# A change to a kernel

A Trainium2 kernel in raw Bass. Each change is traced through the code before it is run; then its result is given, and at the end why.

## The inputs

From the reference program:

~~~python
D_MODEL = 1024
BATCH = 1
SEQ = 128
DEPTH = 2
DEC_BATCH = 1
DEC_SEQ = 512
PAST_LEN = 256
GRID_W = 64
N_EVEN = (DEPTH + 1) // 2
N_ODD = DEPTH // 2
MIX_W = D_MODEL
HALF_W = MIX_W // 2
H_A = 4
DV_A = HALF_W // H_A
DK_A = DV_A // 2
GATE_RANK = 16
GLA_TAU = 16.0
GLA_CHUNK = 64
HD_B = 128
H_B = HALF_W // HD_B
KV_B = H_B // 2
HY_W = HALF_W
FILT_EMB = 33
FILT_BANDS = (FILT_EMB - 1) // 2
FILT_HID = 64
HY_MIN_DECAY = math.log(1e-2) / 1.5
HY_MAX_DECAY = math.log(1e-2) / 0.3
H_D = 4
V_D = HALF_W // H_D
NOPE_D = V_D
ROPE_D = NOPE_D // 2
Q_RANK = D_MODEL // 4
KV_RANK = D_MODEL // 8
FFN_H = -(-8 * D_MODEL // (3 * 256)) * 256
ROPE_THETA = 10000.0
Q_BLOCK = 128
EPS = 1e-6
EVEN_SIZES = [H_A * DK_A, H_A * DK_A, H_A * DV_A, H_A * DV_A, GATE_RANK, GATE_RANK, H_B * HD_B, KV_B * HD_B, KV_B * HD_B]
EVEN_SPLITS = [int(s) for s in np.cumsum(EVEN_SIZES)[:-1]]
IN_EVEN = sum(EVEN_SIZES)
ODD_SIZES = [3 * HY_W, Q_RANK, KV_RANK, ROPE_D]
IN_ODD = sum(ODD_SIZES)
~~~

The reference program's inputs, by name, type and shape:

~~~text
x_prompt: float32 [1, 128, 1024]
x_sample: float32 [1, 512, 1024]
state_gla_fwd: float32 [1, 1, 4, 64, 128]
state_gla_bwd: float32 [1, 1, 4, 64, 128]
cache_gqa_k: float32 [1, 1, 256, 2, 128]
cache_gqa_v: float32 [1, 1, 256, 2, 128]
cache_mla_ckv: float32 [1, 1, 256, 128]
cache_mla_kpe: float32 [1, 1, 256, 64]
c: float32 [1, 1024]
c_ctx: float32 [1024]
w_mod: float32 [2, 1024, 6144]
b_mod: float32 [2, 6144]
w_in_even: float32 [1, 1024, 2592]
w_gla_gate_f: float32 [1, 16, 256]
b_gla_gate_f: float32 [1, 256]
w_gla_gate_b: float32 [1, 16, 256]
b_gla_gate_b: float32 [1, 256]
g_gla_norm: float32 [1, 128]
g_gqa_q: float32 [1, 128]
g_gqa_k: float32 [1, 128]
w_out_even: float32 [1, 1024, 1024]
w_in_odd: float32 [1, 1024, 1984]
w_hy_conv: float32 [1, 3, 1536]
b_hy_conv: float32 [1, 1536]
hy_skip: float32 [1, 512]
w_filt1: float32 [1, 33, 64]
b_filt1: float32 [1, 64]
filt_freq: float32 [1, 64]
w_filt2: float32 [1, 64, 64]
b_filt2: float32 [1, 64]
w_filt3: float32 [1, 64, 1024]
g_mla_q: float32 [1, 256]
w_mla_qb: float32 [1, 256, 768]
g_mla_kv: float32 [1, 128]
w_mla_kvb: float32 [1, 128, 1024]
w_out_odd: float32 [1, 1024, 1024]
w_ffn_in: float32 [2, 1024, 5632]
w_ffn_out: float32 [2, 2816, 1024]
g_final: float32 [1024]
~~~

## The kernel

This version passes the check below. Parts that the changes do not touch are left out, as marked.

~~~python
from contextlib import ExitStack
import math
import numpy as np
import concourse.bass as bass
from concourse import mybir
F32 = mybir.dt.float32
F32R = mybir.dt.float32r
I8 = mybir.dt.int8
ACT = mybir.ActivationFunctionType
ALU = mybir.AluOpType
AX = mybir.AxisListType
P = 128
D = 1024
KD = D // P
LS, LP = 512, 128
T = LS + LP
TT = T // P
T1 = 384
T2 = T - T1
TS = T + 2
PAST = 256
NKEY = PAST + T
H_A, DK, DV = 4, 64, 128
HP = H_A // 2
H_B, KV_B, HD = 4, 2, 128
# ... lines 26 to 29 left out
HY = 512
EPS = 1e-6
TAU = 16.0
GRID_W = 64
FILT_EMB = 33
LEVELS = (64, 32, 16, 8, 4, 2, 1)
NPASS = len(LEVELS) + 1
PAIRS = ((0, 2), (2, 4), (4, 5))
IN_EVEN = 2592
IN_ODD = 1984
NMOD = 24
# ... lines 41 to 46 stand in the diff
    c = {}
    c["c_ident"] = np.eye(P, dtype=f)
    k = np.arange(P)
# ... lines 50 to 54 left out
    def rope(dim, reps):
        n = dim // 4
        row = (np.arange(LS) // GRID_W).astype(f)
        col = (np.arange(LS) % GRID_W).astype(f)
# ... lines 59 to 72 left out
    half = LS // 2
# ... lines 74 to 102 left out
N_EVEN_U = 11
def build_program(nc, i_, o_):
    ctx = ExitStack()
    with ctx:
        def sem(name):
            return ctx.enter_context(nc.semaphore(name))
        sb_at = {}
        place = [(nc.sbuf_base + 31) // 32 * 32]
        def sb(name, shape, dt=F32, at=None):
            size = int(np.prod(shape[1:])) * (1 if dt == I8 else 4)
            if at is None:
                at = place[0]
                place[0] = (at + size + 31) // 32 * 32
                assert place[0] <= nc.sbuf_usable_end, (name, place[0])
            sb_at[name] = at
            return nc.alloc_sbuf_tensor_at(name, shape, dt, offset=at)
# ... lines 119 to 122 left out
        ident = sb("ident", [P, P])
# ... lines 124 to 128 left out
        modrow = sb("modrow", [P, 256])
        rstd = sb("rstd", [P, 1, T])
# ... lines 131 to 137 left out
        hbuf = sb("hbuf", [P, 4, T], at=sb_at["sq"])
        perm = sb("perm", [P, 2, P])
        work_at = place[0]
        raw = [sb(f"raw{s}", [P, 2048]) for s in range(2)]
        whi = [sb(f"whi{s}", [P, 2048], F32R) for s in range(2)]
        wlo = [sb(f"wlo{s}", [P, 2048], F32R) for s in range(2)]
        modw = [sb(f"modw{s}", [P, 2048]) for s in range(2)]
        phase_at = place[0]
        phase_end = nc.sbuf_usable_end
        def area(start, end):
            pos = [start]
            def take(name, shape, dt=F32):
                at = pos[0]
                t = sb(name, shape, dt, at=at)
                pos[0] = (at + int(np.prod(shape[1:])) * (1 if dt == I8 else 4) + 31) // 32 * 32
                assert pos[0] <= end, (name, pos[0] - end)
                return t
            return take
        ta = area(phase_at, phase_end)
# ... lines 157 to 159 left out
        hhi, hlo = tokens(hin_a)
# ... lines 161 to 163 left out
        ta = area(phase_at, phase_end)
        xin = ta("xin", [P, TT, D])
        vrow = ta("vrow", [P, P])
        brow = ta("brow", [P, P])
        ta = area(phase_at + 12 * 4 * HY, phase_end)
        dft = ta("dft", [P, LS // P, LS])
# ... lines 170 to 187 stand in the diff
        ta = area(phase_at, phase_end)
        qa = ta("qa", [P, HP, T])
        ka = ta("ka", [P, HP, T])
# ... lines 191 to 196 left out
        wgate = sb("wgate", [32, 2, 256], at=sb_at["vg"] + 3072)
        scanm = ta("scanm", [P, HP, T])
        ta = area(work_at, phase_at)
        masks = ta("masks", [P, NPASS, P], I8)
# ... lines 201 to 207 left out
        lvl_q = [dd[:, 0], dd[:, 1], qs[:, 0]]
        lvl_k = [mm_[:, 0], mm_[:, 1], qs[:, 1]]
        sct_heads = sct[:, :, :, :].rearrange("p c (g a) t -> p a (c g) t", a=2)
# ... lines 211 to 215 left out
        ta = area(sb_at["qs"], phase_at)
# ... lines 217 to 223 left out
        ta = area(prob_at, phase_at)
        prob = ta("prob", [P, 2, PAST + LS])
        probt = ta("probt", [P, 2, (PAST + LS) // P, P])
        orow = ta("orow", [P, 2, P])
        amax = ta("amax", [P, 20])
# ... lines 229 to 234 stand in the diff
        gp = sb("gp", [P, 2, HY], at=phase_end // 32 * 32 - 4096)
        UW = 644
        CW = UW - 3
        ta = area(hh_at, sb_at["ident"])
# ... lines 239 to 241 left out
        ta = area(b_end, phase_end // 32 * 32 - 8192)
# ... lines 243 to 249 left out
        ta = area(work_at, sb_at["modw0"])
# ... lines 251 to 255 left out
        ta = area(hh_at, sb_at["cq"])
# ... lines 257 to 266 left out
        ta = area(work_at, prob_at)
# ... lines 268 to 273 left out
        ua = ctx.enter_context(nc.psum_tensor("ua", [P, 3, 512], F32))
        ub = ctx.enter_context(nc.psum_tensor("ub", [P, 3, 512], F32))
        pm = ctx.enter_context(nc.psum_tensor("pm", [P, 512], F32))
        pt = ctx.enter_context(nc.psum_tensor("pt", [P, 512], F32))
        sets = [ua, ub]
        banks = [ua[:, 0], ua[:, 1], ua[:, 2], ub[:, 0], ub[:, 1], ub[:, 2], pm[:, :], pt[:, :]]
        s_x = [sem(f"x_loaded{t}") for t in range(TT)]
# ... lines 281 to 287 left out
        xt_t = sem("x_transposed")
        xt_c = sem("x_copied")
        sq_ready = sem("square_ready")
# ... lines 291 to 297 stand in the diff
        w_raw = [sem(f"weights_loaded{s}") for s in range(2)]
        w_up = [sem(f"up_weights_loaded{s}") for s in range(2)]
        w_hi = sem("weights_high_ready")
        w_lo = sem("weights_rest_ready")
        unit_done = sem("unit_multiplied")
        unit_free = [sem(f"unit_evacuated{s}") for s in range(2)]
        m_w = [sem(f"mod_weights_loaded{s}") for s in range(2)]
        m_first = [sem(f"first_mod_weights_loaded{m}") for m in range(5)] + m_w + [sem("last_first_mod_weights_loaded")]
        m_mm = sem("mod_multiplied")
        m_row = sem("mod_rows_copied")
        m_t = sem("mod_transposed")
        m_red = sem("mod_reduced")
        dve_step = sem("dve_step")
        act_step = sem("act_step")
        mask_ld = sem("masks_loaded")
# ... lines 313 to 318 left out
        lvl_d = sem("level_differences")
        lvl_e = sem("level_exponentials")
        lvl_m = sem("level_products")
        sc_mm = sem("scores_multiplied")
        sc_cp = sem("scores_copied")
# ... lines 324 to 372 left out
        f_dec = sem("filter_decay")
        f_pr = sem("filter_projected")
        f_fr = sem("filter_products")
        f_ok = sem("filters_ready")
        g_mm = sem("filter_spectrum_multiplied")
        g_ev = sem("filter_spectrum_copied")
# ... lines 379 to 429 left out
        JOBS = [(h, b) for h in range(4) for b in range(4)] + [(h, 4) for h in range(4)]
        def pairs(eng, n, body, peel_first=False):
            first = 0
            if peel_first:
                body(0, False)
                first = 1
            with eng.Fori(first, n // 2 - 1) as i:
                body(i, False)
# ... lines 438 to 444 stand in the diff
        block = bctx.enter_context(nc.Block())
        def wcols(w, c0, n, kt=KD):
            return w[:, c0:c0 + n].rearrange("(k p) n -> p k n", p=P)
        EVEN_COLS = [(1536, 128), (0, 256), (256, 256), (512, 256), (768, 256), (1024, 256), (1280, 256),
# ... lines 449 to 451 left out
        @block.sync
        def _(sp):
            sp.dma_start(ident[:, :], i_["c_ident"]).then_inc(s_vec, 16)
# ... lines 455 to 460 stand in the diff
            sp.dma_start(dft[:, :, :], i_["c_dft"].rearrange("(t p) f -> p t f", p=P)).then_inc(s_const, 16)
            sp.dma_start(dftp[:, :], i_["c_dft_p"]).then_inc(s_const, 16)
# ... lines 463 to 466 left out
            def mod_load(layer, m, s, wait=True):
                if wait:
                    sp.wait_ge(m_mm, 24 * layer + m - 1)
                src = i_["w_mod"][layer, :, bass.ds(m * 256, 256)].rearrange("(k p) n -> p k n", p=P)
                sp.dma_start(modw[s][:, :].rearrange("p (k n) -> p k n", k=KD), src).then_inc(m_w[s], 16)
            def w_load(u, s, src, kt, n, wait=True):
                if wait:
                    sp.wait_ge(w_lo, u - 1)
                sp.dma_start(raw[s][:, 0:kt * n].rearrange("p (k n) -> p k n", k=kt), src).then_inc(w_raw[s], 16)
            for n, (c0, w) in enumerate(EVEN_COLS):
                if n == 1:
                    sp.wait_ge(m_mm, MOD_FIRST)
                w_load(n, n % 2, wcols(i_["w_in_even"][0], c0, w), KD, w, n >= 2)
                for m in mods_in(n):
                    mod_load(0, m, m % 2)
# ... lines 482 to 494 stand in the diff
                    dst = o_[2 + d][0, 0].rearrange("(g a) k v -> a k g v", a=2)[a]
                    sp.dma_start(dst, stp[64 * a:64 * a + 64, d]).then_inc(out_st, 16)
# ... lines 497 to 507 left out
            def ring_load(u0, hf, s, src, kt, n):
                sp.wait_ge(w_lo, u0 - 1)
                sp.dma_start(raw[s][:, 0:kt * n].rearrange("p (k n) -> p k n", k=kt), src).then_inc(w_raw[s], 16)
            def out_loads(u0, w, kt, with_mod=False):
                def body(i, last):
                    for j in range(2):
                        src = w[:, bass.ds(i * 256 + j * P, P)].rearrange("(k p) n -> p k n", p=P)
# ... lines 515 to 519 left out
            def ffn_loads(layer, u0, with_mod):
                t0 = 0
                for gn in GROUPS:
                    def body(i, last):
                        for j in range(2):
# ... lines 525 to 528 left out
                            sp.dma_start(raw[s][:, D:2 * D].rearrange("p (k n) -> p k n", k=KD), up).then_inc(w_up[s], 16)
# ... lines 530 to 584 left out
        def _(pool):
# ... lines 586 to 594 left out
            n_step = [0]
            def after(ins):
# ... lines 597 to 608 stand in the diff
                    pool.wait_ge(sc_mm, 3 * (r - 2))
                blocks = HP * T // (2 * h)
# ... lines 611 to 616 stand in the diff
                        edge = h - 1 if d == 0 else h
                        ins = pool.tensor_tensor(
                            dst.rearrange("p g (b t) -> p (g b) t", t=2 * h)[:, :, e * h:e * h + h],
# ... lines 620 to 630 stand in the diff
                v = cum[:, d].rearrange("p g (c t) -> p (g c) t", t=P)
                e = P - 1 if d == 0 else 0
                pool.tensor_tensor(dd[:, d].rearrange("p g (c t) -> p (g c) t", t=P), v,
                                   v[:, :, e:e + 1].to_broadcast([P, HP * TT, P]), ALU.subtract).then_inc(st_d, 1)
            pool.wait_ge(unit_done, U_ODD)
# ... lines 636 to 639 left out
            for g, fold, flip in ((gcos, gfold[:, 0], False), (gsin, gfold[:, 1], True)):
                for i, (e, o) in enumerate(((0, 1), (2, 3))):
                    a, b = (g[:, o], g[:, e]) if flip else (g[:, e], g[:, o])
                    pool.tensor_tensor(fold if i == 0 else g[:, 1], a, b, ALU.subtract)
                    pool.tensor_tensor(g[:, e], g[:, e], g[:, o], ALU.add).then_inc(g_ok, 1)
# ... lines 645 to 652 left out
            pool.tensor_tensor(specp[:, 1], tp4[:, 2], tp4[:, 3], ALU.add).then_inc(yp_ok, 1)
# ... lines 654 to 660 left out
        def _(pe):
            pe.wait_ge(s_vec, 16 * 18)
            pe.transpose(pt[:, 0:P], vrow[:, :], ident[:, :])
            pe.transpose(pt[:, P:2 * P], brow[:, :], ident[:, :]).then_inc(vec_t, 1)
            def filter_layer(n):
# ... lines 666 to 670 left out
                w, src = (wf1, zf) if n == 0 else (wf2, farg)
                pe.matmul(pm[0:64, 0:LS], w[:, :], src[:, 0:LS], start=True, stop=True)
                pe.matmul(pt[0:64, 0:LP], w[:, :], src[:, LS:T], start=True, stop=True).then_inc(f_mm, 1)
            def filter_project(t):
                if t >= 2:
                    pe.wait_ge(f_fr, t - 1)
# ... lines 677 to 680 left out
            def filter_spectrum(n):
                if n >= 6:
                    pe.wait_ge(g_ev, n - 5)
                b = banks[n % 6]
                if n < 8:
                    kind, i, odd = n // 4, n // 2 % 2, n % 2
                    cols = slice(kind * 256 + i * P, kind * 256 + i * P + P)
                    for t in (2 * odd, 2 * odd + 1):
                        ins = pe.matmul(b, dft[:, t, cols], (hsum, hdif)[kind][:, t], start=t % 2 == 0, stop=t % 2 == 1)
# ... lines 690 to 696 stand in the diff
                for kk in range(2):
# ... lines 698 to 704 stand in the diff
                if not first:
                    pe.wait_ge(m_red, n)
                for b in range(2):
                    ins = pe.transpose(pt[:, b * P:(b + 1) * P], modrow[:, b * P:(b + 1) * P], ident[:, :])
                ins.then_inc(m_t, 1)
            def norm_sum(q):
                pe.wait_ge(ssq_added, KD * (q + 1))
                pe.matmul(pm[:, 0:T1], ones[:, :], ssq[:, 0:T1], start=True, stop=True)
                pe.matmul(pt[:, 0:T2], ones[:, :], ssq[:, T1:T], start=True, stop=True).then_inc(ssq_sum, 1)
            def first_mm(n):
# ... lines 715 to 717 left out
                if n >= 2:
                    pe.wait_ge(m_red, n - 1)
# ... lines 720 to 724 left out
                ins.then_inc(m_mm, 1)
            def first_tr(n):
                pe.wait_ge(m_row, n + 1)
# ... lines 728 to 730 left out
                ins.then_inc(m_t, 1)
            filter_layer(0)
            for k in range(KD):
                if k >= 2:
                    pe.wait_ge(xt_c, k - 1)
                for t in range(TT):
                    if k == 0:
                        pe.wait_ge(s_x[t], 16)
# ... lines 739 to 770 left out
            def unit(u, s, kt, n, xh, xl, ready=None, turned=False, middle=None, lead=0):
# ... lines 772 to 776 left out
                if turned:
                    for t in range(TT):
# ... lines 779 to 781 left out
                        tok = slice(t * P, (t + 1) * P)
# ... lines 783 to 785 left out
                else:
                    for j in range(n // P):
                        if middle and j == 1:
                            middle()
                        for k in range(kt):
                            if ready and j == 0:
                                pe.wait_ge(ready[0], ready[1] + k + 1)
                            cols = slice(j * P, (j + 1) * P)
                            ins = weight_tile(s, j, wh[:, k, cols], wl[:, k, cols], xh, xl, k, kt, lead)
                ins.then_inc(unit_done, 1)
            def gate_mult(n):
# ... lines 797 to 799 left out
                else:
                    pe.wait_ge(unit_free[0], 1)
                    pe.wait_ge(rs_ready, 1)
# ... lines 803 to 805 left out
            for n, (c0, w) in enumerate(EVEN_COLS):
# ... lines 807 to 816 left out
                if n < 2:
                    pe.wait_ge(g_ev, 9 + n)
                if mods:
                    if n == MOD_AT:
                        pe.wait_ge(gate_x, 4)
                    else:
                        mod_tr(mods[0] - 1)
                    mod_mm_at(mods[0], (mods[0] - MOD_FIRST) // 2 + 1, 0)
# ... lines 825 to 834 stand in the diff
                else:
                    pe.wait_ge(q2_ok, 1)
# ... lines 837 to 853 stand in the diff
                pe.wait_ge(st_q, 2 * d + 2)
                for c in range(TT):
                    if n >= 8:
                        pe.wait_ge(ks_c, n - 7)
                    for g in range(HP):
                        ins = pe.transpose(banks[n % 8][:, g * P:(g + 1) * P],
                                           dd[:, d, g, c * P:(c + 1) * P], ident[:, :])
# ... lines 861 to 905 left out
            for n in range(6):
                src = qg[:, n, 0:LS] if n < H_B else kg[:, n - H_B, PAST:PAST + LS]
# ... lines 908 to 974 left out
            def out_units(u0, kt, xh, xl, ready=None, with_mod=False):
                def body(i, last):
# ... lines 977 to 979 left out
                    for j in range(2):
                        first = isinstance(i, int) and i == 0 and j == 0
# ... lines 982 to 1058 left out
            for n in range(8):
# ... lines 1060 to 1062 left out
                cols = slice(kind * 256 + i * P, kind * 256 + i * P + P)
# ... lines 1064 to 1137 left out
        def _(act):
# ... lines 1139 to 1148 left out
            def vec(name, src, rows):
                r = VEC[name]
                act.dma_start(vrow[r:r + rows, 0:src.shape[-1]], src).then_inc(s_vec, 16)
# ... lines 1152 to 1164 left out
            act.dma_start(zf[:, :], i_["c_z"]).then_inc(f_ld, 16)
            act.dma_start(wf2[:, :], f("w_filt2")).then_inc(f_ld, 16)
            act.dma_start(wf3[:, :], f("w_filt3")).then_inc(f_ld, 16)
            act.dma_start(delta[:, :], i_["c_delta"].to_broadcast([P, HY])).then_inc(f_ld, 16)
            act.dma_start(negt[:, :], i_["c_negt"]).then_inc(f_ld, 16)
# ... lines 1170 to 1176 left out
            def square(q, n):
                if KD * q + n >= 2:
                    act.wait_ge(ssq_added, KD * q + n - 1)
                act.activation(sq[:, n % 2], x[:, n], ACT.Square, scale=D ** -0.5).then_inc(sq_ready, 1)
# ... lines 1181 to 1222 stand in the diff
                if n == MOD_AT:
                    act.wait_ge(gate_x, 4)
                    flat = lambda t: t[:, :, :, :].rearrange("p a g t -> p (a g t)")
                    after(act.activation(flat(lgb), flat(lga), ACT.Abs))
                    after(act.activation(flat(lgb), flat(lgb), ACT.Exp, scale=-1.0))
                    act.activation(flat(lgb), flat(lgb), ACT.Ln, bias=1.0).then_inc(gate_l, 1)
                if n == Z_U:
                    act.wait_ge(unit_done, n + 1)
                    act.activation(zz[:, 0:T1], sets[s][0:32, 0, 0:T1], ACT.Copy)
                    act.activation(zz[:, T1:T], sets[s][0:32, 2, 0:T2], ACT.Copy).then_inc(unit_free[s], 1)
# ... lines 1233 to 1237 left out
                elif n in (VA_U, VA_U + 1, VG_U):
                    act.wait_ge(unit_done, n + 1)
                    dst = vg[:, PAST // P:, :] if n == VG_U else va[:, :, (n - VA_U) * 256:(n - VA_U) * 256 + 256]
                    act.activation(dst, sets[s][:, :, :].rearrange("p b c -> p (b c)")[:, 0:TT * 256]
                                   .rearrange("p (t c) -> p t c", t=TT), ACT.Copy).then_inc(unit_free[s], 1)
                elif n in (RA_U, RA_U + 1):
                    copy_out(n, s, 2, ra[:, 2 * (n - RA_U):2 * (n - RA_U) + 2], ACT.Silu)
                elif n in (QG_U, QG_U + 1):
# ... lines 1246 to 1272 stand in the diff
                edge = cum[:, d].rearrange("p g (c t) -> p g c t", t=P)[:, :, :, P - 1 if d == 0 else 0]
                act.activation(ebl[:, d], edge, ACT.Exp, scale=1.0 / TAU)
                act.activation(dd[:, d], dd[:, d], ACT.Exp, scale=-1.0 / TAU)
                act.activation(qs[:, d], cum[:, d], ACT.Exp, scale=1.0 / TAU).then_inc(st_e, 1)
            mf = mm_[:, :, :, :].rearrange("p a g t -> p (a g t)")
            df = dd[:, :, :, :].rearrange("p a g t -> p (a g t)")
            act.wait_ge(sc_cp, 3 * NPASS)
            for c in range(TT):
# ... lines 1281 to 1283 left out
                act.activation(mf[:, (c % 2) * 512:(c % 2) * 512 + 512], banks[c], ACT.Square,
                               scale=DV ** -0.5).then_inc(o_sq, 1)
                act.wait_ge(o_ss, c + 1)
                act.activation(df[:, c * 512:c * 512 + 512], banks[6 + c % 2], ACT.Ln, bias=epst[:, :]).then_inc(o_ln, 1)
            act.wait_ge(o_ln, TT)
            for c in range(TT):
                r_ = df[:, c * 512:c * 512 + 512]
                act.activation(r_, r_, ACT.Exp, scale=-0.5).then_inc(o_iv, 1)
            def head_norms(base, n_tiles, src):
                for n in range(n_tiles + 1):
                    if n < n_tiles:
                        if n >= 2:
                            act.wait_ge(n_ss, base + n - 1)
                        act.activation(nsq[:, n % 2], src(n), ACT.Square, scale=HD ** -0.5).then_inc(n_sq, 1)
                    if n >= 1:
# ... lines 1299 to 1301 left out
                        act.activation(nrs[:, m, T1:T], pt[:, 0:T2], ACT.Ln, bias=epst[:, :]).then_inc(n_ln, 1)
                act.wait_ge(n_ln, n_tiles)
                for m in range(n_tiles):
                    act.activation(nrs[:, m], nrs[:, m], ACT.Exp, scale=-0.5).then_inc(n_iv, 1)
# ... lines 1306 to 1309 left out
            def attention(layer, scale, dst_hi):
                J = 20 * layer
                for n in range(len(JOBS) + 3):
                    if n < len(JOBS):
                        h, b = JOBS[n]
                        width = PAST + LS if b < 4 else LP
# ... lines 1316 to 1318 left out
                        act.activation(prob[:, n % 2, 0:width],
                                       sets[n % 2][:, 0:2, :].rearrange("p b c -> p (b c)")[:, 0:width], ACT.Exp,
                                       bias=anmax[:, n:n + 1], scale=scale, accum_out=asum[:, n:n + 1]).then_inc(at_e, 1)
# ... lines 1322 to 1329 left out
                    if 0 <= m < len(JOBS):
# ... lines 1331 to 1334 left out
                        act.activation(orow[:, m % 2, :], (pm, pt)[m % 2][:, 0:P], ACT.Copy,
                                       scale=ainv[:, m:m + 1]).then_inc(at_o, 1)
# ... lines 1337 to 1349 left out
            def after_next(u0, i, j, width, last, nxt, up=None):
                if last:
                    if nxt is None:
                        return
                    width, up = nxt
# ... lines 1355 to 1376 left out
            def result_copy(n):
                act.wait_ge(fin_t, n + 1)
                col = slice(n * P, (n + 1) * P)
# ... lines 1380 to 1431 left out
            def middle_taps(g, units):
# ... lines 1433 to 1435 left out
                for n in range(4 * g, 4 * g + 4):
# ... lines 1437 to 1439 left out
                    act.activation((x1c, gv, x0c)[g][:, m % 4, 0:CW], uh[:, m, 1:1 + CW], ACT.Identity, bias=b,
                                   scale=w).then_inc(c_mid, 1)
# ... lines 1442 to 1475 left out
            for n in range(8):
                c, b = n // 2, n % 2
                act.wait_ge(y_f, n + 1)
                tok = slice(0, LS) if b == 0 else slice(LS, T)
# ... lines 1480 to 1509 left out
        def _(dve):
# ... lines 1511 to 1518 left out
            def add_square(q, n):
# ... lines 1520 to 1522 left out
                else:
                    dve.wait_ge(ssq_added, KD * q + n)
                    dve.tensor_tensor(ssq[:, :], ssq[:, :], sq[:, n % 2], ALU.add).then_inc(ssq_added, 1)
# ... lines 1526 to 1540 left out
            def first_row(n):
                dve.wait_ge(m_mm, n + 1)
                if n >= 1:
                    dve.wait_ge(m_t, n)
                dve.tensor_copy(modrow[:, :], sets[n % 2][:, 2, 0:256]).then_inc(m_row, 1)
            def first_reduce(n):
                dve.wait_ge(m_t, n + 1)
                dve.tensor_reduce(mod[:, 0, 2 * n:2 * n + 2, :], sets[n % 2][:, 2, 256:512]
                                  .rearrange("p (b j v) -> p b v j", b=2, v=32)[:, :, 0:2, :], AX.X, ALU.add
# ... lines 1550 to 1558 stand in the diff
                    first_row(k - 2)
                if k >= 3:
# ... lines 1561 to 1564 left out
            def mod_row(n):
                dve.wait_ge(m_mm, n + 1)
                if not (isinstance(n, int) and n == 0):
                    dve.wait_ge(m_t, n)
                dve.tensor_copy(modrow[:, :], pm[:, 0:256]).then_inc(m_row, 1)
            def mod_reduce(layer, n, m):
                dve.wait_ge(m_t, n + 1)
                dst = mod[:, layer, bass.ds(2 * m, 2), :]
                dve.tensor_reduce(dst, pt[:, 0:256].rearrange("p (b j v) -> p b v j", b=2, v=32)[:, :, 0:2, :],
                                  AX.X, ALU.add).then_inc(m_red, 1)
            def filter_combine(t):
                dve.wait_ge(f_pr, t + 1)
                dve.wait_ge(f_dec, t + 1)
                dve.tensor_tensor(ffb[:, 0], sets[t % 2][:, 0], fdec[:, t % 2], ALU.mult)
                ins = dve.tensor_tensor(ffb[:, 1], sets[t % 2][:, 1], fdec[:, t % 2], ALU.mult)
                ins.then_inc(f_fr, 1)
                dve.wait_ge(f_fr, t + 1)
                if t in (0, TT - 1):
                    after(dve.memset(ffb[0:1, 1, :], 0.0))
                dve.tensor_tensor(hsum[:, t], ffb[:, 0], ffb[:, 1], ALU.add)
# ... lines 1585 to 1591 stand in the diff
                    first_reduce(5 + t)
                filter_combine(t)
            def mod_finish(layer, m0, m1):
                dve.wait_ge(m_red, NMOD * layer + m1)
                tiles = slice(2 * m0, 2 * m1)
                for v in range(2):
                    ins = dve.tensor_tensor(mod[:, layer, tiles, v], mod[:, layer, tiles, v],
                                            bmod[:, 48 * layer + 2 * m0:48 * layer + 2 * m1], ALU.add)
                after(ins)
                for at in (SCALE, SCALE + 24):
                    if 2 * m0 <= at < 2 * m1:
# ... lines 1603 to 1628 stand in the diff
                b = vecs[:, VEC["b_gla_gate_f"] + n:VEC["b_gla_gate_f"] + n + 1]
                dve.tensor_scalar(lga[:, d, g, 0:T1], pm[:, 0:T1], b, None, ALU.add)
                dve.tensor_scalar(lga[:, d, g, T1:T], pt[:, 0:T2], b, None, ALU.add).then_inc(gate_x, 1)
            def decays():
                dve.wait_ge(gate_l, 1)
                flat = lambda t: t[:, :, :, :].rearrange("p a g t -> p (a g t)")
                after(dve.scalar_tensor_tensor(flat(lga), flat(lga), 0.0, flat(lgb), ALU.min, ALU.subtract))
# ... lines 1636 to 1641 left out
            def decays_back():
                tiles = lambda t: t.rearrange("p g (c t) -> p (g c) t", t=P)
                c1 = tiles(cum[:, 1])
                after(dve.tensor_tensor(tiles(lga[:, 1]), tiles(lga[:, 1]), c1, ALU.subtract))
                after(dve.tensor_tensor(tiles(lgb[:, 1]), tiles(lga[:, 1]),
                                        c1[:, :, P - 1:P].to_broadcast([P, HP * TT, P]), ALU.add))
                dve.tensor_copy(cum[:, 1], lgb[:, 1]).then_inc(cum_ok, 1)
            for n in range(N_EVEN_U - 1):
                mods = mods_in(n)
                if n in (2, 3):
                    gate_copy(2 * n - 3)
                if mods:
# ... lines 1654 to 1659 stand in the diff
                if mods:
                    mod_reduce(0, mods[0], mods[0])
                    mod_row(mods[1])
                if n == MOD_AT + 1:
# ... lines 1664 to 1674 stand in the diff
                ins = dve.tensor_tensor(q_, q_, qa[:, :, :], ALU.mult)
                if LEVELS[r] > 1:
                    ins = dve.tensor_tensor(k_, k_, ka[:, :, :], ALU.mult)
                ins.then_inc(lvl_m, 1)
            def level_place(r):
# ... lines 1680 to 1699 stand in the diff
                dve.tensor_tensor(qs[:, d], qs[:, d], qa[:, :, :], ALU.mult).then_inc(st_q, 1)
            for n in range(2 * TT):
                dve.wait_ge(ks_t, n + 1)
                dve.tensor_copy(kst[:, n // TT, n % TT], banks[n % 8][:, 0:256]).then_inc(ks_c, 1)
            order = [(0, 0), (1, 3), (0, 1), (1, 2), (0, 2), (1, 1), (0, 4), (1, 4)]
            for n, (d, c) in enumerate(order):
                dve.wait_ge(kv_mm, n + 1)
                kv = banks[n].rearrange("p (g a v) -> p g a v", g=HP, a=2)
# ... lines 1708 to 1720 left out
                for a in range(2):
                    rows = slice(64 * a, 64 * a + 64)
# ... lines 1723 to 1727 left out
            for c in range(TT):
                tok = slice(c * P, (c + 1) * P)
# ... lines 1730 to 1762 left out
            def attention(layer, scale, dst):
                J = 20 * layer
                def maximum(n):
                    width = PAST + LS if JOBS[n][1] < 4 else LP
# ... lines 1767 to 1772 left out
                for n in range(len(JOBS) + 4):
# ... lines 1774 to 1786 left out
                    if 0 <= m < len(JOBS):
                        h, b = JOBS[m]
                        dve.wait_ge(at_hi, J + m + 1)
                        tok = slice(b * P, (b + 1) * P)
# ... lines 1791 to 1793 left out
            def after_next(u0, i, j, width, last, nxt):
                if last:
                    if nxt is None:
                        return
                    width = nxt
# ... lines 1799 to 1813 left out
            def out_stage(layer, half, u0, width, nxt, q=None, h_out=None, with_mod=False):
# ... lines 1815 to 1819 left out
                def add(n, j):
# ... lines 1821 to 2046 left out
    arrays, ins, outs = {}, {}, []
    for name, a in [(n, np.ascontiguousarray(inputs[n])) for n in _INS] + list(host_constants().items()):
        arrays[f"in_{name}"] = a
        ins[name] = nc.dram_tensor(f"in_{name}", a.shape, mybir.dt.from_np(a.dtype), kind="ExternalInput").ap()
# ... lines 2051 to 2061 left out
~~~

## The check

Each version is built for the chip and then run in the instruction-level simulator with its race detector on. The run must end, and the outputs must be finite and agree with the reference within bounds. A version can fail by a data race, a semaphore race, a deadlock, NaN or inf, wrong values, a read of memory that it has not written, or a refusal by the build. The simulator fills memory that was never written with NaN and refuses most reads of bytes that still belong to an earlier tile.

## Change 1, to the kernel above

~~~diff
--- before.py
+++ after.py
@@ -41,6 +41,7 @@
 MOD_FIRST = 8
 MOD_AT = 3
 MOD_HALF = (NMOD - MOD_FIRST) // 2 + 1
+MOD_LEVELS = 16
 SHIFT, SCALE, GATE = 0, 8, 16
 def host_constants():
     f = np.float32
@@ -170,18 +171,18 @@
         dftp = ta("dftp", [P, 2 * LP])
         hsum = ta("hsum", [P, TT, HY])
         ta = area(sb_at["whi0"], sb_at["modw0"] - TT * HY * 4)
-        fdec = ta("fdec", [P, 2, HY])
+        fdec = sb("fdec", [P, 2, HY], at=phase_at + 8 * 4 * HY)
         ffb = ta("ffb", [P, 2, HY])
         farg = ta("farg", [64, T])
         wf1 = ta("wf1", [FILT_EMB, 64])
         wf2 = ta("wf2", [64, 64])
         wf3 = ta("wf3", [64, 2 * HY])
-        delta = ta("delta", [P, HY])
-        negt = ta("negt", [P, TT])
         gspec = sb("gspec", [P, 10, HY], at=phase_at)
         hdif = sb("hdif", [P, TT, HY], at=sb_at["modw0"] - TT * HY * 4)
         fk = sb("fk", [64, T], at=sb_at["hsum"] + TT * HY * 4)
         zf = sb("zf", [FILT_EMB, T], at=sb_at["fk"] + 4 * T)
+        delta = sb("delta", [P, HY], at=sb_at["zf"] + 4 * T)
+        negt = sb("negt", [P, TT], at=sb_at["delta"] + 4 * HY)
         mod_first = [sb(f"mod_first{m}", [P, 2048], at=hh_at + 8192 * m) for m in range(5)] + [
             modw[0], modw[1], raw[1]]
         spilled = nc.dram_tensor("filter_spectrum", [P, 10, HY], F32).ap()
@@ -229,6 +230,7 @@
         anmax = ta("anmax", [P, 20])
         asum = ta("asum", [P, 20])
         ainv = ta("ainv", [P, 20])
+        mod_tail = sb("mod_tail", [P, 2048], at=sb_at["ident"] - 8192)
         gcos = sb("gcos", [P, 4, HY], at=sb_at["modw0"])
         gsin = sb("gsin", [P, 4, HY], at=sb_at["modw1"])
         gfold = sb("gfold", [P, 2, HY], at=phase_end // 32 * 32 - 8192)
@@ -291,7 +293,6 @@
         ssq_added = sem("square_added")
         ssq_sum = sem("squares_summed")
         rs_ready = sem("rstd_ready")
-        hx = sem("h_scaled")
         hmod = sem("h_modulated")
         h_hi = sem("h_high_ready")
         h_lo = sem("h_rest_ready")
@@ -438,7 +439,7 @@
             body(n // 2 - 1, True)
         def mods_in(n):
             m = MOD_FIRST + 2 * (n - MOD_AT)
-            return (m, m + 1) if n >= MOD_AT and m < NMOD else ()
+            return (m, m + 1) if n >= MOD_AT and m < MOD_LEVELS else ()
         def modcol(layer, tile, v):
             return mod[:, layer, tile, v:v + 1]
         bctx = ExitStack()
@@ -455,6 +456,7 @@
             for t in range(TT):
                 src = i_["x_sample"][0, t * P:(t + 1) * P] if t < LS // P else i_["x_prompt"][0]
                 sp.dma_start(xin[:, t], src).then_inc(s_x[t], 16)
+            sp.wait_ge(s_x[2], 16)
             for m in range(MOD_FIRST):
                 src = i_["w_mod"][0, :, m * 256:(m + 1) * 256].rearrange("(k p) n -> p k n", p=P)
                 sp.dma_start(mod_first[m][:, :].rearrange("p (k n) -> p k n", k=KD), src).then_inc(m_first[m], 16)
@@ -482,13 +484,24 @@
                 if n == 1:
                     sp.wait_ge(g_ev, 10)
                     sp.dma_start(spilled, gspec[:, :, :]).then_inc(g_out, 16)
+            def level_mod_load(m):
+                src = i_["w_mod"][0, :, m * 256:(m + 1) * 256].rearrange("(k p) n -> p k n", p=P)
+                dst = modw[1] if m % 2 == 0 else mod_tail
+                sp.dma_start(dst[:, :].rearrange("p (k n) -> p k n", k=KD), src).then_inc(m_w[1 - m % 2], 16)
+            sp.wait_ge(m_mm, MOD_LEVELS)
+            level_mod_load(MOD_LEVELS)
+            sp.wait_ge(w_lo, N_EVEN_U)
+            sp.dma_start(masks[:, :, :], i_["c_masks"]).then_inc(mask_ld, 16)
             sp.wait_ge(unit_done, N_EVEN_U)
-            sp.dma_start(masks[:, :, :], i_["c_masks"]).then_inc(mask_ld, 16)
+            level_mod_load(MOD_LEVELS + 1)
             sp.wait_ge(s_zero, 3)
             for d, name in enumerate(("state_gla_fwd", "state_gla_bwd")):
                 for a in range(2):
                     src = i_[name][0, 0].rearrange("(g a) k v -> a k g v", a=2)[a]
                     sp.dma_start(st[64 * a:64 * a + 64, d, 3 * d, :, a], src).then_inc(st_ld, 16)
+            for m in range(MOD_LEVELS + 2, NMOD):
+                sp.wait_ge(m_mm, m - 1)
+                level_mod_load(m)
             for d in range(2):
                 sp.wait_ge(kv_up, 7 + d)
                 for a in range(2):
@@ -597,12 +610,6 @@
                 n_step[0] += 1
                 ins.then_inc(pool_step, 1)
                 pool.wait_ge(pool_step, n_step[0])
-            pool.wait_ge(rs_ready, 1)
-            for k in range(KD):
-                if k >= 4:
-                    pool.wait_ge(h_lo, k - 3)
-                pool.tensor_tensor(hbuf[:, k % 4], x[:, k], rstd[:, 0], ALU.mult).then_inc(hx, 1)
-            pool.wait_ge(unit_done, N_EVEN_U)
             def level_diff(r):
                 h = LEVELS[r]
                 if r >= 3:
@@ -611,6 +618,8 @@
                 for side, dst in enumerate((lvl_q[r % 3], lvl_k[r % 3])):
                     if side and h == 1:
                         continue
+                    if side and r == 1:
+                        pool.wait_ge(unit_done, N_EVEN_U)
                     for e in range(2):
                         d = 1 - e if side == 0 else e
                         v = cum[:, d].rearrange("p g (b t) -> p (g b) t", t=2 * h)
@@ -620,11 +629,13 @@
                             v[:, :, e * h:e * h + h], v[:, :, edge:edge + 1].to_broadcast([P, blocks, h]), ALU.subtract)
                 ins.then_inc(lvl_d, 1)
             pool.wait_ge(cum_ok, 1)
+            pool.wait_ge(w_lo, N_EVEN_U)
             level_diff(0)
+            level_diff(1)
             for d in range(2):
                 ins = pool.memset(st[:, d, 3 * d], 0.0)
             ins.then_inc(s_zero, 1)
-            for r in range(1, len(LEVELS)):
+            for r in range(2, len(LEVELS)):
                 level_diff(r)
             for d in range(2):
                 pool.wait_ge(sc_mm, 21 if d == 0 else 15)
@@ -690,7 +701,7 @@
                 else:
                     ins = pe.matmul(b, dftp[:, (n - 8) * LP:(n - 7) * LP], (hsum, hdif)[n - 8][:, 4], start=True, stop=True)
                 ins.then_inc(g_mm, 1)
-            def mod_mm_at(n, half, s, first=False):
+            def mod_mm_at(n, half, s, first=False, w=None):
                 pe.wait_ge(m_w[s], 16 * half + 16)
                 if not first:
                     pe.wait_ge(m_row, n)
@@ -698,7 +709,7 @@
                     for j in range(4):
                         k = 2 * j + kk
                         ins = pe.matmul(pm[32 * j:32 * j + 32, 0:256], sc[:, k, :],
-                                        modw[s][:, k * 256:(k + 1) * 256], start=kk == 0, stop=kk == 1)
+                                        (w or modw[s])[:, k * 256:(k + 1) * 256], start=kk == 0, stop=kk == 1)
                 ins.then_inc(m_mm, 1)
             def mod_tr(n, first=False):
                 pe.wait_ge(m_row, n + 1)
@@ -825,10 +836,16 @@
                 unit(n, n % 2, KD, w, hhi, hlo, ready=(h_lo, 0) if n == 0 else None,
                      turned=n in (VA_U, VA_U + 1, VG_U), middle=middle if mods or n in beside else None)
                 if mods and not mods_in(n + 1):
-                    mod_tr(NMOD - 1)
+                    mod_tr(MOD_LEVELS - 1)
             pe.wait_ge(unit_free[0], 6)
             pe.wait_ge(unit_free[1], 5)
+            def level_mod_mm(m):
+                mod_mm_at(m, (m - MOD_FIRST) // 2 + 1, 1 - m % 2, w=mod_tail if m % 2 else None)
             for r in range(NPASS):
+                if r >= 2:
+                    mod_tr(MOD_LEVELS + r - 2)
+                if r >= 1:
+                    level_mod_mm(MOD_LEVELS + r - 1)
                 if r < NPASS - 1:
                     pe.wait_ge(lvl_m, r + 1)
                     keys, queries = lvl_k[r % 3] if LEVELS[r] > 1 else ka, lvl_q[r % 3]
@@ -837,17 +854,21 @@
                     keys, queries = ka, q2
                 for m, (c0, c1) in enumerate(PAIRS):
                     n = 3 * r + m
-                    if n >= 4:
-                        pe.wait_ge(sc_cp, n - 3)
+                    if n >= 3:
+                        pe.wait_ge(sc_cp, n - 2)
                     for c in range(c0, c1):
                         tok = slice(c * P, (c + 1) * P)
                         for g in range(HP):
                             col = (2 * (c - c0) + g) * P
                             for a in range(2):
                                 rows = slice(64 * a, 64 * a + 64)
-                                ins = pe.matmul(banks[2 * (n % 4) + a][:, col:col + P], keys[rows, g, tok],
+                                ins = pe.matmul(banks[2 * (n % 3) + a][:, col:col + P], keys[rows, g, tok],
                                                 queries[rows, g, tok], start=True, stop=True)
                     ins.then_inc(sc_mm, 1)
+            mod_tr(NMOD - 2)
+            level_mod_mm(NMOD - 1)
+            mod_tr(NMOD - 1)
+            pe.wait_ge(m_red, NMOD)
             n = 0
             pe.wait_ge(sc_cp, 3 * NPASS)
             for d in range(2):
@@ -1181,42 +1202,59 @@
             for k in range(KD):
                 if k == 3:
                     filter_sine(0)
+                act.wait_ge(xt_t, k + 1)
+                act.activation(x[:, k, 0:T1], sets[k % 2][:, 0, 0:T1], ACT.Copy)
+                act.activation(x[:, k, T1:T], sets[k % 2][:, 1, 0:T2], ACT.Copy).then_inc(xt_c, 1)
                 act.wait_ge(xt_c, k + 1)
                 square(0, k)
             filter_sine(1)
+            def filter_decay(t):
+                if t >= 2:
+                    act.wait_ge(f_fr, t - 1)
+                act.activation(fdec[:, t % 2], delta[:, :], ACT.Exp, scale=negt[:, t:t + 1]).then_inc(f_dec, 1)
+            filter_decay(0)
+            filter_decay(1)
             def norm_scale(q):
                 act.wait_ge(ssq_sum, q + 1)
                 inv_sqrt(rstd[:, 0], ((slice(0, T1), pm[:, 0:T1]), (slice(T1, T), pt[:, 0:T2]))).then_inc(rs_ready, 1)
-            norm_scale(0)
-            for t in range(TT):
-                if t >= 2:
-                    act.wait_ge(f_fr, t - 1)
-                act.activation(fdec[:, t % 2], delta[:, :], ACT.Exp, scale=negt[:, t:t + 1]).then_inc(f_dec, 1)
-            def spectrum_out(n):
-                act.wait_ge(g_mm, n + 1)
-                act.activation(gspec[:, n], banks[n % 6], ACT.Copy).then_inc(g_ev, 1)
-            for n in range(4):
-                spectrum_out(n)
-            def norm():
-                for k in range(KD):
-                    act.wait_ge(hmod, k + 1)
-                    act.activation(hhi[:, k], hbuf[:, k % 4], ACT.Copy).then_inc(h_hi, 1)
-                    if k < 3:
-                        spectrum_out(4 + 2 * k)
-                        spectrum_out(5 + 2 * k)
             def w_high(u, s, width):
                 act.wait_ge(w_raw[s], 16 * (u // 2) + 16)
                 if u >= 2:
                     act.wait_ge(unit_done, u - 1)
                 act.activation(whi[s][:, 0:width], raw[s][:, 0:width], ACT.Copy).then_inc(w_hi, 1)
             w_high(0, 0, KD * EVEN_COLS[0][1])
-            norm()
+            norm_scale(0)
+            for t in range(2, TT):
+                filter_decay(t)
+            def spectrum_out(n):
+                act.wait_ge(g_mm, n + 1)
+                act.activation(gspec[:, n], banks[n % 6], ACT.Copy).then_inc(g_ev, 1)
+            for n in range(4):
+                spectrum_out(n)
+            for k in range(KD):
+                act.wait_ge(hmod, k + 1)
+                for v, (a, b) in enumerate(((0, LS), (LS, T))):
+                    ins = act.activation(hhi[:, k, a:b], hbuf[:, k % 4, a:b], ACT.Identity,
+                                         bias=modcol(0, SHIFT + k, v))
+                ins.then_inc(h_hi, 1)
+                if k < 3:
+                    spectrum_out(4 + 2 * k)
+                    spectrum_out(5 + 2 * k)
             def copy_out(u, s, tiles, dst, func=ACT.Copy, scale=1.0):
                 act.wait_ge(unit_done, u + 1)
                 act.activation(dst[:, :, 0:T1], sets[s][:, 0:tiles, 0:T1], func, scale=scale)
                 act.activation(dst[:, :, T1:T], sets[s][:, 2, 0:tiles * T2].rearrange("p (j t) -> p j t", j=tiles),
                                func, scale=scale).then_inc(unit_free[s], 1)
+            def level_exp(r):
+                act.wait_ge(lvl_d, r + 1)
+                q_, k_ = lvl_q[r % 3], lvl_k[r % 3]
+                ins = act.activation(q_, q_, ACT.Exp, scale=1.0 / TAU)
+                if LEVELS[r] > 1:
+                    ins = act.activation(k_, k_, ACT.Exp, scale=-1.0 / TAU)
+                ins.then_inc(lvl_e, 1)
             for n, (c0, w) in enumerate(EVEN_COLS):
+                if n + 1 == N_EVEN_U:
+                    level_exp(0)
                 if n + 1 < N_EVEN_U:
                     w_high(n + 1, (n + 1) % 2, KD * EVEN_COLS[n + 1][1])
                 s = n % 2
@@ -1246,27 +1284,34 @@
                     copy_out(n, s, 2, qg[:, 2 * (n - QG_U):2 * (n - QG_U) + 2])
                 elif n == KG_U:
                     copy_out(n, s, 2, kg[:, :, PAST:NKEY])
-            def level_exp(r):
-                act.wait_ge(lvl_d, r + 1)
-                q_, k_ = lvl_q[r % 3], lvl_k[r % 3]
-                ins = act.activation(q_, q_, ACT.Exp, scale=1.0 / TAU)
-                if LEVELS[r] > 1:
-                    ins = act.activation(k_, k_, ACT.Exp, scale=-1.0 / TAU)
-                ins.then_inc(lvl_e, 1)
-            level_exp(0)
             level_exp(1)
             act.activation(q2[:, :, :], qa[:, :, :], ACT.Copy, scale=2.0).then_inc(q2_ok, 1)
-            for m, (c0, c1) in enumerate(PAIRS):
-                act.wait_ge(sc_mm, m + 1)
-                for a in range(2):
-                    src = banks[2 * m + a].rearrange("p (c t) -> p c t", t=P)
-                    for e in range(2):
-                        rows, cols = slice(64 * e, 64 * e + 64), slice(64 - 64 * e, 128 - 64 * e)
-                        ins = act.activation(sct_heads[rows, a, 2 * c0:2 * c1, cols], src[rows, 0:2 * (c1 - c0), cols],
-                                             ACT.Copy)
-                ins.then_inc(sc_cp, 1)
-            for r in range(2, len(LEVELS)):
+            def level_mod_row(m):
+                act.wait_ge(m_mm, m + 1)
+                act.wait_ge(m_t, m)
+                act.activation(modrow[:, :], pm[:, 0:256], ACT.Copy).then_inc(m_row, 1)
+            def level_corners(r):
+                h = LEVELS[r]
+                for m, (c0, c1) in enumerate(PAIRS):
+                    n = 3 * r + m
+                    act.wait_ge(sc_mm, n + 1)
+                    for a in range(2):
+                        src = banks[2 * (n % 3) + a].rearrange("p (c t) -> p c t", t=P)
+                        for e in range(P // h):
+                            rows = slice(h * e, h * e + h)
+                            o = h * (e ^ 1)
+                            ins = act.activation(sct_heads[rows, a, 2 * c0:2 * c1, o:o + h],
+                                                 src[rows, 0:2 * (c1 - c0), o:o + h], ACT.Copy)
+                    ins.then_inc(sc_cp, 1)
+            level_corners(0)
+            level_exp(2)
+            level_mod_row(MOD_LEVELS)
+            level_corners(1)
+            for r in range(3, len(LEVELS)):
                 level_exp(r)
+                level_mod_row(MOD_LEVELS + r - 2)
+            for m in range(MOD_LEVELS + len(LEVELS) - 2, NMOD):
+                level_mod_row(m)
             act.wait_ge(sc_mm, 3 * NPASS)
             for d in range(2):
                 act.wait_ge(st_d, d + 1)
@@ -1550,9 +1595,6 @@
                                   ).then_inc(m_red, 1)
             filter_argument(0)
             for k in range(KD):
-                dve.wait_ge(xt_t, k + 1)
-                dve.tensor_copy(x[:, k, 0:T1], sets[k % 2][:, 0, 0:T1])
-                dve.tensor_copy(x[:, k, T1:T], sets[k % 2][:, 1, 0:T2]).then_inc(xt_c, 1)
                 if k >= 1:
                     add_square(0, k - 1)
                 if k >= 2:
@@ -1585,7 +1627,13 @@
                 ins = dve.tensor_tensor(hdif[:, t], ffb[:, 0], ffb[:, 1], ALU.subtract)
                 ins.then_inc(f_ok, 1)
                 dve.wait_ge(f_ok, t + 1)
+            def w_rest(u, s, width):
+                dve.wait_ge(w_hi, u + 1)
+                dve.tensor_tensor(wlo[s][:, 0:width], raw[s][:, 0:width], whi[s][:, 0:width].bitcast(F32),
+                                  ALU.subtract).then_inc(w_lo, 1)
             for t in range(TT):
+                if t == 2:
+                    w_rest(0, 0, KD * EVEN_COLS[0][1])
                 if t < 2:
                     first_row(6 + t)
                 if t < 3:
@@ -1603,26 +1651,26 @@
                         m_ = mod[:, layer, at:at + 8]
                         after(dve.tensor_scalar(m_, m_, 1.0, None, ALU.add))
             mod_finish(0, 0, MOD_FIRST)
-            def norm():
-                for k in range(KD):
-                    t = hbuf[:, k % 4]
-                    dve.wait_ge(hx, k + 1)
-                    for v, (a, b) in enumerate(((0, LS), (LS, T))):
-                        ins = dve.tensor_scalar(t[:, a:b], t[:, a:b], modcol(0, SCALE + k, v), modcol(0, SHIFT + k, v),
-                                                ALU.mult, ALU.add)
-                    ins.then_inc(hmod, 1)
-                    if k >= 1:
-                        h_rest(k - 1)
-                h_rest(KD - 1)
+            def h_scaled(k):
+                if k >= 4:
+                    dve.wait_ge(h_lo, k - 3)
+                if k == 0:
+                    dve.wait_ge(rs_ready, 1)
+                for v, (a, b) in enumerate(((0, LS), (LS, T))):
+                    ins = dve.scalar_tensor_tensor(hbuf[:, k % 4, a:b], x[:, k, a:b], modcol(0, SCALE + k, v),
+                                                   rstd[:, 0, a:b], ALU.mult, ALU.mult)
+                ins.then_inc(hmod, 1)
             def h_rest(k):
                 dve.wait_ge(h_hi, k + 1)
-                dve.tensor_tensor(hlo[:, k], hbuf[:, k % 4], hhi[:, k].bitcast(F32), ALU.subtract).then_inc(h_lo, 1)
-            def w_rest(u, s, width):
-                dve.wait_ge(w_hi, u + 1)
-                dve.tensor_tensor(wlo[s][:, 0:width], raw[s][:, 0:width], whi[s][:, 0:width].bitcast(F32),
-                                  ALU.subtract).then_inc(w_lo, 1)
-            w_rest(0, 0, KD * EVEN_COLS[0][1])
-            norm()
+                for v, (a, b) in enumerate(((0, LS), (LS, T))):
+                    ins = dve.scalar_tensor_tensor(hlo[:, k, a:b], hbuf[:, k % 4, a:b], modcol(0, SHIFT + k, v),
+                                                   hhi[:, k, a:b].bitcast(F32), ALU.add, ALU.subtract)
+                ins.then_inc(h_lo, 1)
+            for k in range(KD):
+                h_scaled(k)
+                if k >= 1:
+                    h_rest(k - 1)
+            h_rest(KD - 1)
             def gate_copy(n):
                 d, g = n // 2, n % 2
                 dve.wait_ge(gate_mm, n + 1)
@@ -1654,6 +1702,8 @@
                     if n > MOD_AT:
                         mod_reduce(0, mods[0] - 1, mods[0] - 1)
                     mod_row(mods[0])
+                elif mods_in(n - 1):
+                    mod_reduce(0, MOD_LEVELS - 1, MOD_LEVELS - 1)
                 w_rest(n + 1, (n + 1) % 2, KD * EVEN_COLS[n + 1][1])
                 if n in (1, 2):
                     gate_copy(2 * n - 2)
@@ -1664,11 +1714,6 @@
                     decays()
                 if n == MOD_AT + 2:
                     decays_back()
-            for m in mods_in(N_EVEN_U - 1):
-                mod_reduce(0, m - 1, m - 1)
-                mod_row(m)
-            mod_reduce(0, NMOD - 1, NMOD - 1)
-            mod_finish(0, MOD_FIRST, NMOD)
             def level_prod(r):
                 q_, k_ = lvl_q[r % 3], lvl_k[r % 3]
                 dve.wait_ge(lvl_e, r + 1)
@@ -1680,20 +1725,24 @@
                 for m, (c0, c1) in enumerate(PAIRS):
                     n = 3 * r + m
                     dve.wait_ge(sc_mm, n + 1)
-                    dve.wait_ge(sc_cp, n - 2)
+                    if n == 6:
+                        dve.wait_ge(sc_cp, n)
                     for a in range(2):
-                        src = banks[2 * (n % 4) + a].rearrange("p (c t) -> p c t", t=P)[:, 0:2 * (c1 - c0)]
+                        src = banks[2 * (n % 3) + a].rearrange("p (c t) -> p c t", t=P)[:, 0:2 * (c1 - c0)]
                         ins = dve.copy_predicated(sct_heads[:, a, 2 * c0:2 * c1],
                                                   masks[:, r:r + 1, :].to_broadcast([P, 2 * (c1 - c0), P]), src)
                     ins.then_inc(sc_cp, 1)
-            level_prod(0)
-            level_prod(1)
+            for r in range(3):
+                level_prod(r)
             dve.wait_ge(mask_ld, 16)
             for r in range(2, NPASS):
-                if r < NPASS - 1:
-                    level_prod(r)
-                level_place(r - 1)
-            level_place(NPASS - 1)
+                if r + 1 < NPASS - 1:
+                    level_prod(r + 1)
+                mod_reduce(0, MOD_LEVELS + r - 2, MOD_LEVELS + r - 2)
+                level_place(r)
+            for m in range(NMOD - 2, NMOD):
+                mod_reduce(0, m, m)
+            mod_finish(0, MOD_FIRST, NMOD)
             for d in range(2):
                 dve.wait_ge(st_e, d + 1)
                 dve.tensor_tensor(dd[:, d], dd[:, d], ka[:, :, :], ALU.mult).then_inc(st_q, 1)
~~~

### Trace

1. Diff, in order.
   - `MOD_LEVELS = 16`; `mods_in` stops at 16, so level-0 mods 16..23 move into the score phase.
   - `fdec` moves to `phase_at + 16384`. `delta` and `negt` move behind `zf`. `ffb` and its followers stay in the area that starts at `whi0`.
   - `mod_tail` is new, at `ident - 8192`.
   - `hx` goes. `sp` waits `s_x[2]`; `level_mod_load` is added and the masks load moves.
   - Pool loses the `hbuf` scaling. `level_diff(0)` and `level_diff(1)` move earlier, with waits on `w_lo` and `unit_done`.
   - PE gets `w=`, mod work in the score loop and bank index `n % 3`.
   - ACT takes over the x copies, decays 0 and 1, an early `w_high(0)`, the shift bias, `level_corners` and `level_mod_row`.
   - DVE loses the x copies and gets `w_rest(0)` at t == 2, `h_scaled`, a new `h_rest` and a new placing loop.

2. New place of `fdec`. `xin` is [P, 5, 1024], 20480 bytes from `phase_at`; `fdec` takes bytes 16384 to 20480, which is `xin[:, 4]`. Does a decay overwrite x before its transpose? ACT writes decay 0 only after its k = 7 trip has waited `xt_t` at 8, so every transpose has read `xin`. `gspec[:, 8:10]` shares the bytes. Spectra 8 and 9 multiply `hsum[:, 4]` and `hdif[:, 4]`, produced after `f_fr` 5, when DVE has finished with `fdec`. The PE wait for those tiles is in left-out lines. Nothing printed contradicts it.

3. Area at `whi0`, offsets from `whi0`, new layout:
   - `ffb` 0..4096
   - `farg` 4096..6656
   - `wf1` ..6912
   - `wf2` ..7168
   - `wf3` ..11264

   Before the change `fdec` held 0..4096 and `ffb` 4096..8192. Removing the `ta` call for `fdec` slides `ffb` to offset 0. `whi[0]` is 8192 bytes at offset 0, and `wlo[0]` starts at 16384. `hdif` covers 22528..32768. The old `delta` and `negt` ended at 17440, inside `wlo[0]`, and that overlap is gone.

4. Early `w_high(0)`. It is `w_high(0, 0, KD * EVEN_COLS[0][1])` with `EVEN_COLS[0] = (1536, 128)`, so the width is 1024 elements, 4096 bytes, offsets 0..4096 of `whi0`. Those are exactly `ffb`'s bytes. Is `ffb` still live then? On ACT the call now follows `filter_decay(0)` and `filter_decay(1)` and precedes `norm_scale(0)`. Its waits are `w_raw[0]` at 16 and nothing else, since u = 0 skips `unit_done`. On DVE, `filter_combine(0)` waits `f_pr` 1 and `f_dec` 1, writes `ffb[:, 0]` and `ffb[:, 1]`, then reads both for `hsum` and `hdif`. `f_dec` 1 comes from decay 0, before `w_high(0)` on ACT, so it orders nothing against the `whi[0]` write. Combine 1 waits `f_dec` 2, likewise earlier. `f_pr` is a PE increment for projection t. Projections 0 and 1 skip the `f_fr` wait, and no printed line makes them depend on `w_hi`.

5. Could DVE be kept past both combines before ACT writes? ACT's next wait on the filter is inside `filter_decay(2)`, `f_fr` at 1, which comes after `w_high(0)`. No printed wait stands between `f_dec` 2 and `w_high(0)`. Could ACT finish before combine 0? DVE's first wait on `w_hi` is `w_rest(0)` at t == 2, after both combines. So the ACT write of `whi[0]` and the DVE writes and reads of `ffb` in trips 0 and 1 are unordered, on the same 4096 bytes of all 128 partitions.

6. Later trips. At t = 2, `w_rest(0)` reads `whi[0]` after combines 0 and 1 may have overwritten it. Combines 2, 3 and 4 then rewrite `ffb`, so by t = 4 the high weights of unit 0 are filter products on any timing. PE `unit(0, ...)` would multiply by them. Even without a race report the values are wrong. In the old order `w_high(0)` followed `spectrum_out(0..3)`, which wait `g_mm`.

7. `wlo[0]` from `w_rest(0)`: offsets 16384..20480, clear of `wf3` (ends 11264) and of `hdif` (starts 22528). That half of the early weight split has its room.

8. x copies on ACT: banks 0 and 1 of `sets[k % 2]`, `xt_t` k+1 before, `xt_c` after. The first mod rows sit in bank 2, so no bank is shared. DVE `h_scaled` reads x after `rs_ready` 1, later on ACT. Ordered.

9. Modulation algebra: `hbuf = x*scale*rstd`; `hhi` is that plus shift, and `hlo = (hbuf + shift) - hhi`. `h_scaled(k)` waits `h_lo` k-3 for its slot (k = 4 waits 1, k = 7 waits 4). Consistent.

10. Level mods, semaphore counts. `m_w[1]` holds 16 from the first loads plus 64 from mods 9..15, 80 in all. Mod 16 brings 96, and half = 8 // 2 + 1 = 5 waits 96. Mod 17 brings `m_w[0]` to 96, same half. Mod 18 waits 112, and its load waits `m_mm` 17. Mod 23 has half 8, waits 144, and gets it.

11. Score loop. Banks 2*(n % 3) + a stay in 0..5, and n waits `sc_cp` n-2 (n = 3 waits 1, n = 23 waits 21). DVE at n = 6 waits `sc_cp` 6, after both ACT corner passes. `pm` is released by `m_row`, `pt` by `m_red`. PE r = 2: `mod_tr(16)` needs `m_row` 17, which ACT gives before `level_corners(1)`. At r = 7, `mod_tr(21)` needs `m_red` 21, given by DVE at its r = 6. No cycle appears. Rows 32*e start on quadrants.

12. Early `level_diff` writes and `mod_tail` lie among buffers whose allocations are left out, so they are not decided here.

13. Ranking. The overlap of `ffb` and `whi[0]` is met first, in the filter phase, with no semaphore between the ACT write and DVE trips 0 and 1. The detector should report it before the corrupted weights reach an output. Expected: a data race, with wrong values behind it.

Verdict before the run: it fails with a data race (chance of passing: 4 in 100).

### Result

The version failed with a data race.

~~~text
RaceCondition: Single-core race (core 0)
WRITE(ffb_88) without proper synchronization with prior op WRITE(whi0_71) which is Activation instruction #53, but this WRITE is only synchronized with Activation instructions through #51.
Prior Instruction I-10506 : ACT Activation wait:S[weights_loaded0]>=16 out=[dt.float32r@whi0_71_set:[[2048, 128], [1, 1024]]] in=[dt.float32@raw0_69_set:[[2048, 128], [1, 1024]], 0, 1, 0] func=ActivationFunctionType.Copy  update:S[weights_high_ready]++1
Current Instruction I-12698 : DVE TensorTensor wait:S[filter_decay]>=1 out=[dt.float32@ffb_88_set:[[1024, 128], [1, 512]]] in=[dt.float32@ua_set:[[1536, 128], [1, 512]], dt.float32@fdec_87_set:[[1024, 128], [1, 512]]] op=AluOpType.mult 
~~~

## Trying a fix

Steps 4 and 5 found this. Prior I-10506, ACT's Activation #53, is `w_high(0)` writing 1024 elements of `whi0`; current I-12698 is DVE's `filter_combine(0)` writing `ffb`, waiting `filter_decay` 1 and synchronized only through ACT #51. To keep the early `w_high(0)`, the patch must supply separate bytes.

~~~diff
--- before.py
+++ after.py
@@ -171,5 +171,5 @@
         dftp = ta("dftp", [P, 2 * LP])
         hsum = ta("hsum", [P, TT, HY])
-        ta = area(sb_at["whi0"], sb_at["modw0"] - TT * HY * 4)
+        ta = area(sb_at["whi0"] + 2 * HY * 4, sb_at["modw0"] - TT * HY * 4)
         fdec = sb("fdec", [P, 2, HY], at=phase_at + 8 * 4 * HY)
         ffb = ta("ffb", [P, 2, HY])
~~~

`ffb` returns to offsets 4096..8192 from `whi0`, beyond unit 0's 4096 bytes. `farg` then starts at 8192 and `wf3` ends at 15360, below `wlo[0]` at 16384 and `hdif` at 22528. The early weight split stays. No semaphore count changes. The risk is a second fault hidden until now, most likely where `level_diff`, `mod_tail` or `delta` share bytes with left-out buffers; the printed counts of the score loop hold, so passing is likely. Chance of passing: 86 in 100.

The patched version passed the check.

The pass confirms that the race at `ffb` is gone and that no second fault stopped the run; the patched version was not run on a chip. The patch cures the fault: it separates the bytes and adds no wait. It gives up only 4096 bytes of room in the area and keeps the early `w_high(0)`. The left-out buffers named as a risk stay unread, and no hunk was tested alone.

## Why change 1 failed

The rule, from the message and the code, is that a wait on the increment of an engine's compute instruction covers that engine's compute instructions only up to the one that gives it. A later one on the same bytes needs another ordering, direct or through another engine. Before the change, `fdec` held the first 4096 bytes, which kept `ffb` off them.

A chip would be harmed too, as the code settles: `w_rest(0)` at t == 2 waits `w_hi`, so combines 2 to 4 overwrite the finished high weights before unit 0 uses them, since its matmuls wait `h_lo`, which DVE gives after the combines. This was not run on a chip.

The trace in hindsight. Steps 4 and 5 decided it, and both hold. The corrupted weights of step 6 have the same root, and the patched version removes it. Step 2 leaned on left-out PE waits for spectra 8 and 9, and step 4 on partly left-out `filter_project` lines; step 12 left the early `level_diff` writes and `mod_tail` undecided. The patched version keeps all of these, so the simulator accepts them; their order on a chip was not run.

To carry over. When a buffer is taken out of a packed area, recompute the offsets of everything that slides down, and test each against the other names on those bytes, above all where the same change issues one of their writers earlier.
